# A change to a kernel

A Trainium2 kernel in raw Bass. Each change is traced through the code before it is run; then its result is given, and at the end why.

## The inputs

From the reference program:

~~~python
D_MODEL = 1024
BATCH = 1
SEQ = 256
DEPTH = 2
N_MIXERS = 3
N_HEADS = 8
HEAD_DIM = D_MODEL // N_HEADS
ROT_DIM = HEAD_DIM // 4
ROPE_THETA = 500000.0
MOBA_BLOCK = 256
MOBA_TOPK = 3
Q_CHUNK = 16
POOL_WINDOWS = (2, 4, 8, 16)
N_POOL_GROUPS = len(POOL_WINDOWS)
POOL_GROUP_DIM = D_MODEL // N_POOL_GROUPS
CONV_WIDTH = 3
D_FF = 4 * D_MODEL
NORM_EPS = 1e-6
NEG_INF = -1e30
CHUNK = 64
N_A_LAYERS = DEPTH // 2
N_B_LAYERS = DEPTH - N_A_LAYERS
MLA_HEADS = 8
Q_LORA = 384
KV_LORA = 256
NOPE_DIM = 128
ROPE_DIM = 64
V_DIM = 128
ROPE_THETA_2 = 10000.0
Q_BLOCK = 128
B_HEADS = 16
B_HEAD_DIM = 64
LEFT_CHUNKS = 8
BAND = (LEFT_CHUNKS + 1) * CHUNK
MAX_REL = 256
REL_TABLE = MAX_REL + CHUNK
D_FF_2 = -(-8 * D_MODEL // (3 * 256)) * 256
EPS = 1e-6
_drawn_inputs = setup_inputs
def setup_inputs(seed=0):
    out = dict(first_inputs(seed))
    for name, value in second_inputs(seed + 1).items():
        if name != "x":
            out[name + "_2"] = value
    return out
def setup_inputs(seed=0):
    import zlib
    import numpy as np
    out = dict(_drawn_inputs(seed))
    spreads = {}
    factors = {'norm_mix': 4.478, 'mla_g_q_2': 4.225, 'b_rel_table_2': 3.767}
    for name, (base, spread) in spreads.items():
        noise = np.random.default_rng([zlib.crc32(name.encode()), seed]).standard_normal(out[name].shape)
        drawn = base * np.exp(spread * noise) if base else spread * noise
        out[name] = __import__('jax').numpy.asarray(drawn.astype(out[name].dtype))
    for name, factor in factors.items():
        out[name] = (out[name] * factor).astype(out[name].dtype)
    return out
~~~

## The kernel

This version passes the check below. Parts that the changes do not touch are left out, as marked.

~~~python
from contextlib import ExitStack
import concourse.bass as bass
from concourse import mybir
F32 = mybir.dt.float32
F32R = mybir.dt.float32r
I32 = mybir.dt.int32
ALU = mybir.AluOpType
ACT = mybir.ActivationFunctionType
P = 128
T = 256
TT = T // P
D = 1024
KT = D // P
DFF1 = 4 * D
DFF2 = 2816
W = 2048
SLOTS = 4
HALF = 512
FC = 256
EPS = 1e-6
# ... lines 21 to 29 left out
H1, HD1, ROT1 = 8, 128, 16
QL, KVL, ROT2 = 384, 256, 32
REL = 320
C_IDENT = 0
# ... lines 34 to 36 left out
C_BAND = C_CHUNKED + T
C_ONES = C_BAND + 4 * 3 * P
NCONST = C_ONES + P
CHUNKS = []
def plan():
    def add(kind, n, width=W):
        first = len(CHUNKS)
# ... lines 44 to 46 left out
        first = len(CHUNKS)
# ... lines 48 to 54 left out
        first = len(CHUNKS)
# ... lines 56 to 61 left out
    at = {}
# ... lines 63 to 79 left out
AT = plan()
# ... lines 81 to 103 left out
NORMS = ["mix0", "mlp0", "mix1", "mlp1", "final", "pre0", "lora", "post0", "fpre0", "fpost0",
         "kvsrc", "post1", "fpre1", "fpost1"]
NORM = {name: i for i, name in enumerate(NORMS)}
def two_blocks(nc, a, out):
    with ExitStack() as ctx:
        def sb(name, shape, dt=F32):
            return ctx.enter_context(nc.sbuf_tensor(name, shape, dt))
        def sem(name):
            return ctx.enter_context(nc.semaphore(name))
# ... lines 113 to 116 left out
        xs = sb("xs", [P, TT, D])
        junk = sb("junk", [P, D])
        act_hi = sb("act_hi", [P, KT, T], F32R)
        act_lo = sb("act_lo", [P, KT, T], F32R)
        rows = sb("rows", [P, ROW_SLOTS, D])
        const = sb("const", [P, NCONST])
        arena = sb("arena", [P, 8192])
# ... lines 124 to 129 left out
        NA = ROT1 + ROT2
        ang = sb("ang", [P, TT, NA])
        turns = sb("turns", [P, TT, NA])
        red = sb("red", [P, TT, NA])
        red2 = sb("red2", [P, TT, NA])
        cos = sb("cos", [P, TT, NA])
# ... lines 136 to 148 stand in the diff
        relu = arena[:, 0:512]
        hf = arena[:, 512:1024]
        gate = arena[:, 1024:1536]
        bias = arena[:, 0:2048].rearrange("p (a n) -> p a n", a=8)
        probs = sb("probs", [P, 3, 3 * P])
        probsT = sb("probsT", [P, 2, 3 * P])
        V = xs
        V2 = arena[:, 2048:4096].rearrange("p (t n) -> p t n", t=TT)
        ident = const[:, C_IDENT:C_IDENT + P]
# ... lines 158 to 160 left out
        ps = ctx.enter_context(nc.psum_tensor("ps", [P, 8 * HALF], F32))
        def bank(b, lo=0, hi=HALF):
            return ps[:, b * HALF + lo:b * HALF + hi]
# ... lines 164 to 166 left out
        w_used = sem("w_used")
        row_loaded = [sem(f"row_loaded{s}") for s in range(ROW_SLOTS)]
        first_row_loaded = sem("first_row_loaded")
        row_used = sem("row_used")
# ... lines 171 to 182 left out
        x_ready = sem("x_ready")
        squares = sem("squares")
        var_ready = sem("var_ready")
        root_ready = sem("root_ready")
        xs_ready = sem("xs_ready")
        turned = sem("turned")
        act_hi_ready = sem("act_hi_ready")
        act_lo_ready = sem("act_lo_ready")
        acc_part = sem("acc_part")
        pool_part = sem("pool_part")
        scale_ready = sem("scale_ready")
# ... lines 194 to 196 left out
        qkv_v = sem("qkv_copied_dve")
        roped = sem("roped")
        heads_turned = sem("heads_turned")
# ... lines 200 to 211 stand in the diff
        kn_copied = sem("kn_copied")
        v_copied = sem("v_copied")
        kT_copied = sem("kT_copied")
        vs_copied = sem("vs_copied")
        qT_copied = sem("qT_copied")
        class Ffn:
            def __init__(self, name, first):
                self.first = first
                self.scaled = sem(name + "_scaled")
                self.act_done = sem(name + "_act_done")
                self.h_done = sem(name + "_h_done")
                self.hi_done = sem(name + "_hi_done")
                self.lo_done = sem(name + "_lo_done")
# ... lines 225 to 230 stand in the diff
                self.normed = sem(name + "_normed")
                self.p_turned = sem(name + "_p_turned")
                self.p_copied = sem(name + "_p_copied")
                self.mixed = sem(name + "_mixed")
                self.o_hi = sem(name + "_o_hi")
                self.o_lo = sem(name + "_o_lo")
        mlp = [Ffn("mlp0", AT["mlp0"]), Ffn("mlp1", AT["mlp1"])]
        ffn = [Ffn("ffn0", AT["ffn0"]), Ffn("ffn1", AT["ffn1"])]
# ... lines 239 to 244 stand in the diff
                "pre1": 7, "fpre1": 8}
        XSR = {"mix0": 0, "mlp0": 1, "mix1": 2, "mlp1": 3, "pre0": 4, "lora": 5, "fpre0": 6,
               "kvsrc": 7, "pre1": 8, "fpre1": 9}
        ACTN = {"mix0": 0, "mlp0": 1, "mix1": 2, "mlp1": 3, "pre0": 4, "lora": 5, "fpre0": 6,
                "kvsrc": 7, "pre1": 8, "fpre1": 9}
        ACC = {"wo": 0, "mlp0": 1, "mlp1": 2, "mwo": 3, "ffn0": 4, "bwo": 5, "ffn1": 6}
# ... lines 251 to 257 stand in the diff
            return h, t, slice(h * HALF, (h + 1) * HALF)
        def act_quarter(acts, name, p):
            h, t, _ = quarter(name, p)
            return acts[:, 4 * h:4 * h + 4, t * P:(t + 1) * P]
# ... lines 262 to 267 stand in the diff
        w_down1 = a["mlp_w_down"].rearrange("l (n k p) f -> l n p k f", p=P, k=2)
        w_gate2 = a["ffn_w_gate_2"].rearrange("l (k p) (n f) -> l n p k f", p=P, f=FC)
        w_up2 = a["ffn_w_up_2"].rearrange("l (k p) (n f) -> l n p k f", p=P, f=FC)
# ... lines 271 to 315 left out
        def row(name, lo=0, hi=D):
            return rows[:, ROW[name] % ROW_SLOTS, lo:hi]
        def wait_row(eng, name):
            if name == "mix0":
                eng.wait_ge(first_row_loaded, 16)
            else:
                eng.wait_ge(row_loaded[ROW[name] % ROW_SLOTS], ROW_LANDED[name])
# ... lines 323 to 397 left out
        BOTH = "both token tiles"
        def norm_stat(name, t, what, lo=0, hi=1):
            n = 2 * NORM[name]
            return stat[:, what, n:n + 2, 0] if t is BOTH else stat[:, what, n + t, lo:hi]
        def squares_after(name, t):
            n = 2 * NORM[name] + t + 1
            if NORM[name] > NORM["lora"]:
                n += 2
            elif name == "lora":
                n += t + 1
            return n
# ... lines 409 to 467 left out
        def _(act):
# ... lines 469 to 479 left out
            def hi_before(c):
                while cursor[0] < NCH and PREV[cursor[0]] < c:
                    hi_next()
# ... lines 483 to 486 left out
            def sum_squares(name, t, src, width, col=0):
                nc.scalar.activation(junk[:, col * HALF:col * HALF + width], src, ACT.Square,
                                     accum_out=norm_stat(name, t, 0, col, col + 1)).then_inc(squares, 1)
            def root(name, t, width=1):
                count = 2 if t is BOTH else 1
                act.wait_ge(var_ready, 2 * NORM[name] + (2 if t is BOTH else t + 1))
                nc.scalar.activation(norm_stat(name, t, 2, 0, width), norm_stat(name, t, 1, 0, width),
                                     ACT.Sqrt).then_inc(root_ready, count)
            def stats(name):
                for t in range(TT):
                    act.wait_ge(x_ready, x_done(name, t))
                    if t:
                        act.wait_ge(squares, squares_after(name, 0))
                    sum_squares(name, t, x[:, t, :], D)
                root(name, BOTH)
            def copy_turned(name):
                for p in range(4):
                    act.wait_ge(turned, 4 * TURN[name] + p + 1)
                    nc.scalar.activation(act_quarter(act_hi, name, p), bank(4 + p).rearrange("p (k t) -> p k t", t=P),
                                         ACT.Copy).then_inc(act_hi_ready, 1)
            def attention(at, w_o):
                pairs = at.heads == 16
                for h in range(at.heads + 3):
# ... lines 510 to 515 left out
                    if 0 <= g < at.heads and (not pairs or g % 2):
                        act.wait_ge(at.mixed, g + 1)
                        k = g // 2 if pairs else g
                        nc.scalar.activation(act_hi[:, k, :], bank(7, 0, T), ACT.Copy).then_inc(at.o_hi, 1)
                    if h < at.heads:
                        act.wait_ge(at.maxed, h + 1)
                        for t in range(TT):
# ... lines 523 to 529 stand in the diff
                        preload(ACT.Sqrt)
                    if due(cursor[0], w_o, h, at.heads):
                        hi_next()
            def mlp_layer(f, layer):
                n0 = f.first
                def head(i, first):
                    act.wait_ge(w_used, n0 + 1 if first else i * 2 + n0)
# ... lines 537 to 539 left out
                def tail(i, first, last=False):
                    act.wait_ge(f.h_done, i + 1)
                    if not first and not last:
                        act.wait_ge(w_used, i * 2 + (n0 + 1))
# ... lines 544 to 619 left out
            for b in range(4):
                act.wait_ge(pooled, b + 1)
                nc.scalar.activation(act_hi[:, 2 * b:2 * b + 2, :].rearrange("p k t -> p (k t)"), bank(4 + b),
                                     ACT.Copy).then_inc(act_hi_ready, 1)
            hi_before(AT["pool"])
            copy_turned("mlp1")
# ... lines 626 to 674 stand in the diff
            copy_turned("fpre0")
            stats("fpre0")
            preload(ACT.Silu)
            ffn_layer(ffn[0])
            hi_before(ffn[0].first + 32)
# ... lines 680 to 683 left out
            act.wait_ge(diagonal_ready, 2 * SPREAD["kvsrc"] + 2)
            for n in range(2):
                c = AT["kvv"] + 2 * n
                hi_before(c + 1)
                act.wait_ge(w_used, c + 2)
                nc.scalar.activation(V2[:, 0, n * HALF:(n + 1) * HALF], bank(2 * n), ACT.Copy,
                                     scale=norm_stat("kvsrc", 0, 6)).then_inc(vs_copied, 1)
# ... lines 691 to 701 left out
        def _(dve):
            cursor = [0]
            links = [0]
            def link(ins):
                links[0] += 1
                ins.then_inc(chain, 1)
                dve.wait_ge(chain, links[0])
# ... lines 709 to 712 left out
            def lo_before(c):
                while cursor[0] < NCH and PREV[cursor[0]] < c:
                    lo_next()
# ... lines 716 to 719 left out
            def mean_square(name, t, widths=(D,), before=None):
                dve.wait_ge(squares, squares_after(name, 1 if t is BOTH else t))
                for i, w in enumerate(widths):
                    ins = nc.vector.tensor_scalar(norm_stat(name, t, 1, i, i + 1), norm_stat(name, t, 0, i, i + 1),
                                                  norm_stat(before, t, 4) if before else 1.0 / w, EPS,
                                                  ALU.mult, ALU.add)
                ins.then_inc(var_ready, 2 if t is BOTH else 1)
# ... lines 727 to 742 left out
            def scaled(dst, src, name, t, gain, col=0):
                return nc.vector.scalar_tensor_tensor(out=dst, in0=src, scalar=norm_stat(name, t, 6, col, col + 1),
                                                      in1=gain, op0=ALU.mult, op1=ALU.mult)
            def norm(name):
                inverse_root(name, BOTH)
                wait_row(dve, name)
                for p in range(4):
                    h, t, cols = quarter(name, p)
# ... lines 751 to 764 left out
            def late_roots(name, square=False):
                inverse_root(name, BOTH)
                if square:
                    link(nc.vector.tensor_tensor(norm_stat(name, BOTH, 4), norm_stat(name, BOTH, 6),
                                                 norm_stat(name, BOTH, 6), ALU.mult))
                else:
                    dve.sem_inc(scale_ready, 2)
            def gained(name, p):
# ... lines 773 to 784 stand in the diff
                for p in range(4):
                    dve.wait_ge(act_hi_ready, 4 * ACTN[name] + p + 1)
                    nc.vector.tensor_tensor(act_quarter(act_lo, name, p), bank(4 + p).rearrange("p (k t) -> p k t", t=P),
                                            act_quarter(act_hi, name, p).bitcast(F32), ALU.subtract)\
                        .then_inc(act_lo_ready, 1)
            def residual(done, acc, scales=None, then=None):
                for p in range(4):
                    h, t, cols = quarter(then, p)
                    dve.wait_ge(*((acc_part, 3 * acc + p + 1) if p < 3 else (w_used, done)))
                    part = bank(2 * t + h)
                    if scales:
                        ins = nc.vector.scalar_tensor_tensor(out=x[:, t, cols], in0=part,
                                                             scalar=norm_stat(scales, t, 4),
                                                             in1=x[:, t, cols], op0=ALU.mult, op1=ALU.add)
                    else:
                        ins = nc.vector.tensor_tensor(x[:, t, cols], x[:, t, cols], part, ALU.add)
                    ins.then_inc(x_ready, 1)
                    if then:
                        gained(then, p)
            def post(name, before=None, then=None):
                wait_row(dve, name)
                for t in range(TT):
# ... lines 807 to 809 left out
                    for h in range(2):
                        cols = slice(h * HALF, (h + 1) * HALF)
# ... lines 812 to 817 left out
            def rope(src, dst, c, s, n, tmp):
                x1, x2 = src
                y1, y2 = dst
                nc.vector.tensor_tensor(tmp[0], x1, c, ALU.mult)
                nc.vector.tensor_tensor(tmp[1], x2, s, ALU.mult)
                nc.vector.tensor_tensor(tmp[2], x2, c, ALU.mult)
                link(nc.vector.tensor_tensor(tmp[3], x1, s, ALU.mult))
                nc.vector.tensor_tensor(y1, tmp[0], tmp[1], ALU.subtract)
                return nc.vector.tensor_tensor(y2, tmp[2], tmp[3], ALU.add)
            def attention(at, masks, w_o):
                pairs = at.heads == 16
                for h in range(at.heads + 4):
                    if h < at.heads:
# ... lines 831 to 833 left out
                        for t in range(TT):
                            lo, hi = (0, P) if t == 0 else (P, 3 * P)
                            ins = nc.vector.tensor_tensor_reduce(
# ... lines 837 to 844 stand in the diff
                        c = at.col + 2 * g
                        link(nc.vector.reciprocal(soft[:, 3, c:c + 2], soft[:, 2, c:c + 2]))
                        for t in range(TT):
                            lo, hi = (0, P) if t == 0 else (P, 3 * P)
                            ins = nc.vector.tensor_scalar(probs[:, g % 3, lo:hi], probs[:, g % 3, lo:hi],
# ... lines 850 to 852 left out
                    if 0 <= g < at.heads and (not pairs or g % 2):
                        k = g // 2 if pairs else g
                        dve.wait_ge(at.o_hi, k + 1)
                        nc.vector.tensor_tensor(act_lo[:, k, :], bank(7, 0, T), act_hi[:, k, :].bitcast(F32),
                                                ALU.subtract).then_inc(at.o_lo, 1)
                    if h and due(cursor[0], w_o, h - 1, at.heads):
                        lo_next()
            def hidden_lo(f, i, last=False):
                hi, lo = (last_hhi, last_hlo) if last else (hhi, hlo)
                dve.wait_ge(f.hi_done, i + 1)
# ... lines 863 to 869 stand in the diff
                    if not first:
                        dve.wait_ge(f.lo_done, i)
                    nc.vector.tensor_tensor(hf, relu, relu, ALU.mult).then_inc(f.h_done, 1)
                lo_before(n0)
# ... lines 874 to 876 left out
                with dve.Fori(0, (NM - 2) // 2) as n:
                    for u in range(2):
                        i = n * 2 + 1 + u
                        square(i)
                        for m in (3 + 2 * u + extra, 4 + 2 * u + extra):
# ... lines 882 to 887 stand in the diff
            def ffn_layer(f, name):
                n0 = f.first
                def scale_gate(i, value, first=False):
                    dve.wait_ge(w_used, value)
                    if not first:
                        dve.wait_ge(f.act_done, i)
                    nc.vector.tensor_tensor(by_token(gate), by_token(bank(4)), scales_2, ALU.mult)\
                        .then_inc(f.scaled, 1)
                def gated(i, value, first=False):
                    dve.wait_ge(f.act_done, i + 1)
                    dve.wait_ge(w_used, value)
                    if not first:
                        dve.wait_ge(f.lo_done, i)
                    nc.vector.tensor_tensor(hf, relu, bank(5), ALU.mult).then_inc(f.h_done, 1)
# ... lines 902 to 954 left out
            for n in range(6):
# ... lines 956 to 960 left out
                if n < 4:
                    dve.wait_ge(qkv_v, n + 1)
                    dve.wait_ge(qkv_a, n + 1)
                    v4 = qk_tok[:, :, n * HALF:(n + 1) * HALF].rearrange("p t (h d) -> p t h d", d=HD1)
                    halves = (v4[:, :, :, 0:ROT1], v4[:, :, :, ROT1:2 * ROT1])
                    tmp = [rope_tmp[:, q, 0:TT * 4 * ROT1].rearrange("p (t h d) -> p t h d", t=TT, d=ROT1)
# ... lines 967 to 979 left out
            for b in range(4):
                dve.wait_ge(act_hi_ready, 4 * ACTN["mix1"] + b + 1)
                nc.vector.tensor_tensor(act_lo[:, 2 * b:2 * b + 2, :].rearrange("p k t -> p (k t)"), bank(4 + b),
                                        act_hi[:, 2 * b:2 * b + 2, :].rearrange("p k t -> p (k t)").bitcast(F32),
                                        ALU.subtract).then_inc(act_lo_ready, 1)
            lo_before(AT["pool"])
            wait_row(dve, "pool_scale")
            for p in range(4):
                h, t, cols = quarter("mlp1", p)
                dve.wait_ge(*((pool_part, p + 1) if p < 3 else (w_used, AT["pool"] + 1)))
                link(nc.vector.tensor_tensor(xs[:, t, cols], bank(2 * t + h), row("pool_scale")[:, cols], ALU.mult))
                nc.vector.tensor_tensor(x[:, t, cols], x[:, t, cols], xs[:, t, cols], ALU.add).then_inc(x_ready, 1)
                gained("mlp1", p)
# ... lines 993 to 1063 stand in the diff
            split_turned("fpre0")
            diagonals("fpre0")
            ffn_layer(ffn[0], "fpre0")
            lo_before(ffn[0].first + 32)
# ... lines 1068 to 1070 left out
            dve.wait_ge(turned, 4 * TURN["kvsrc"] + 4)
# ... lines 1072 to 1074 left out
            for j in range(4):
                lo_before(AT["kvk"] + j)
                dve.wait_ge(w_used, AT["kvk"] + j + 1)
# ... lines 1078 to 1102 left out
        def _(pe):
            def wait_chunk(value):
                pe.wait_ge(lo_ready, value)
            def product(dst, left, right, start, stop, **kw):
                nc.tensor.matmul(dst, lhsT=left[0], rhs=right[0], start=start, stop=False, **kw)
                nc.tensor.matmul(dst, lhsT=left[0], rhs=right[1], start=False, stop=False, **kw)
                return nc.tensor.matmul(dst, lhsT=left[1], rhs=right[0], start=False, stop=stop, **kw)
            def slot(c):
                s = SLOT[c]
                return (whi[:, s, :], wlo[:, s, :])
            def cols(w, lo, hi):
# ... lines 1114 to 1123 stand in the diff
                    for k in range(k0, k1):
                        ins = nc.tensor.transpose(bank(4 + p, (k - k0) * P, (k - k0 + 1) * P),
                                                  xs[:, t, k * P:(k + 1) * P], ident)
                    ins.then_inc(turned, 1)
            def wait_acts(name, count=4):
                pe.wait_ge(act_lo_ready, 4 * ACTN[name] + count)
# ... lines 1130 to 1325 left out
            for n, (h, t) in enumerate(QUARTERS):
# ... lines 1327 to 1333 left out
                ins.then_inc(pool_part if n < 3 else w_used, 1)
# ... lines 1335 to 1337 left out
            for t in range(TT):
                for j in range(4):
                    c = AT["wa"] + j
                    wait_chunk(c + 1)
                    if j % 2 == 0:
# ... lines 1343 to 1395 stand in the diff
                    for k in range(2):
                        vals = tuple(w[:, k * D:(k + 1) * D].rearrange("p (h d) -> p h d", d=256)[:, :, 128:256]
# ... lines 1398 to 1405 stand in the diff
                nc.tensor.matmul(o, lhsT=qT[:, h, t * P:(t + 1) * P], rhs=kT[:, h, keys(t)], start=True, stop=False)
                lo = 64 * (h % 2)
                return nc.tensor.matmul(o, lhsT=qrT[lo:lo + 64, h // 2, t * P:(t + 1) * P],
                                        rhs=krT[lo:lo + 64, keys(t)], start=False, stop=True)
# ... lines 1410 to 1413 left out
            for j in range(4):
# ... lines 1415 to 1418 left out
                tiles_out(slot(c), 4 + j % 2, "kvsrc" if j == 0 else None).then_inc(w_used, 1)
# ... lines 1420 to 1438 left out
                tiles_out(slot(c), 4 + j % 2, "pre1" if j == 0 else None).then_inc(w_used, 1)
# ... lines 1440 to 1466 left out
        at = C_BAND + g * 3 * P
# ... lines 1468 to 1490 left out
~~~

## The check

Each version is built for the chip and then run in the instruction-level simulator with its race detector on. The run must end, and the outputs must be finite and agree with the reference within bounds. A version can fail by a data race, a semaphore race, a deadlock, NaN or inf, wrong values, a read of memory that it has not written, or a refusal by the build. The simulator fills memory that was never written with NaN and refuses most reads of bytes that still belong to an earlier tile.

## Change 1, to the kernel above

~~~diff
--- before.py
+++ after.py
@@ -136,13 +136,14 @@
         sin = sb("sin", [P, TT, NA])
         stat = sb("stat", [P, 7, 2 * len(NORMS), 2])
         scale_row = sb("scale_row", [P, T])
+        q_scale = sb("q_scale", [P, 2, TT])
         table = sb("table", [P, 10])
         soft = sb("soft", [P, 4, 2 * (8 + 8 + 16)])
         qk_tok = arena[:, 0:4096].rearrange("p (t n) -> p t n", t=TT)
         qT = arena[:, 4096:6144].rearrange("p (h t) -> p h t", t=T)
         kT = arena[:, 6144:8192].rearrange("p (h t) -> p h t", t=T)
         rope_tmp = junk[:, 0:1024].rearrange("p (a n) -> p a n", a=4)
-        lora = arena[:, 0:1408].rearrange("p (t n) -> p t n", t=TT)
+        key_row = arena[:, 0:512].rearrange("p (a t) -> p a t", a=2)
         qr_tok = arena[:, 1408:2432].rearrange("p (t n) -> p t n", t=TT)
         qrT = arena[:, 2432:3456].rearrange("p (h t) -> p h t", t=T)
         krT = arena[:, 3456:3712]
@@ -200,12 +201,13 @@
         heads_copied = sem("heads_copied")
         pooled = sem("pooled")
         acc_wa = sem("acc_wa")
-        lora_a = sem("lora_copied_act")
-        lora_v = sem("lora_copied_dve")
+        key_diagonals = sem("key_diagonals")
+        key_rows_made = sem("key_rows_made")
+        key_rows_copied = sem("key_rows_copied")
+        kr_scaled = sem("kr_scaled")
         kr_copied = sem("kr_copied")
         kr_roped = sem("kr_roped")
         qn_copied = sem("qn_copied")
-        qr_copied = sem("qr_copied")
         qr_turned = sem("qr_turned")
         qr_roped = sem("qr_roped")
         qrT_copied = sem("qrT_copied")
@@ -225,6 +227,7 @@
         class Attn:
             def __init__(self, name, heads, scale, first_col):
                 self.heads, self.scale, self.col = heads, scale, first_col
+                self.by_row = None
                 self.scored = sem(name + "_scored")
                 self.maxed = sem(name + "_maxed")
                 self.exped = sem(name + "_exped")
@@ -239,6 +242,7 @@
         moba = Attn("moba", 8, 128.0 ** -0.5, 0)
         mla = Attn("mla", 8, 192.0 ** -0.5, 16)
         chk = Attn("chk", 16, 64.0 ** -0.5, 32)
+        mla.by_row = q_scale
         XR = {"mix0": 0, "mlp0": 1, "mix1": 2, "mlp1": 3, "final": 4, "pre0": 5, "fpre0": 6,
               "kvsrc": 7, "pre1": 7, "fpre1": 8}
         TURN = {"mix0": 0, "mlp0": 1, "mlp1": 2, "pre0": 3, "lora": 4, "fpre0": 5, "kvsrc": 6,
@@ -251,7 +255,8 @@
         BY_QUARTERS = ("mlp0", "mix1", "mlp1", "final", "pre0")
         def x_done(name, t):
             return 4 * XR[name] + (3 + t if name in BY_QUARTERS else 2 * (t + 1))
-        BY_TILES = ("fpre0", "kvsrc", "pre1", "fpre1")
+        BY_TILES = ("lora", "fpre0", "kvsrc", "pre1", "fpre1")
+        TAKEN_AT = {"pre0": "final"}
         SPREAD = {"fpre0": 0, "kvsrc": 1, "fpre1": 2}
         def quarter(name, p):
             h, t = (p % 2, p // 2) if name in BY_TILES else (p // 2, p % 2)
@@ -262,6 +267,10 @@
         def by_token(ap):
             return ap.rearrange("p (f t) -> p f t", t=T)
         scales_2 = scale_row[:, :].unsqueeze(1).broadcast_to([P, 2, T])
+        key_scales_2 = key_row[:, 0, :].unsqueeze(1).broadcast_to([P, 2, T])
+        def lora_acc(t, lo, hi):
+            at = (2 * t + 1) * HALF - 352
+            return ps[:, at + lo:at + hi]
         block = ctx.enter_context(nc.Block())
         w_qkv = a["attn_w_qkv"][0].rearrange("(h k p) (n f) -> h n p k f", h=2, p=P, f=HALF)
         w_up1 = a["mlp_w_up"].rearrange("l (k p) (n f) -> l n p k f", p=P, f=FC)
@@ -523,7 +532,8 @@
                             lo, hi = (0, P) if t == 0 else (P, 3 * P)
                             c = at.col + 2 * h + t
                             nc.scalar.activation(probs[:, h % 3, lo:hi], probs[:, h % 3, lo:hi], ACT.Exp,
-                                                 bias=soft[:, 1, c:c + 1], scale=at.scale,
+                                                 bias=soft[:, 1, c:c + 1],
+                                                 scale=at.scale if at.by_row is None else at.by_row[:, 0, t:t + 1],
                                                  accum_out=soft[:, 2, c:c + 1])\
                                 .then_inc(at.exped, 1)
                     if h == at.heads - 1:
@@ -626,49 +636,64 @@
             stats("mlp1")
             mlp_layer(mlp[1], 1)
             hi_before(mlp[1].first + 31)
+            copy_turned("pre0")
+            hi_before(AT["wa"])
             stats("final")
-            copy_turned("pre0")
-            stats("pre0")
-            hi_before(AT["wa"])
-            act.wait_ge(scale_ready, 4)
-            act.wait_ge(acc_wa, 1)
-            nc.scalar.activation(lora[:, 0, :], ps[:, HALF - 352:HALF + 352], ACT.Copy, scale=norm_stat("pre0", 0, 6)).then_inc(lora_a, 1)
             for t in range(TT):
-                act.wait_ge(*((lora_v, 1) if t else (lora_a, 1)))
-                sum_squares("lora", t, lora[:, t, 0:QL], QL, 0)
-                sum_squares("lora", t, lora[:, t, QL:QL + KVL], KVL, 1)
-                root("lora", t, 2)
-                if t == 0:
-                    hi_before(AT["wa"] + 2)
+                act.wait_ge(x_ready, x_done("pre0", t))
+                act.wait_ge(squares, squares_after("pre0", t) - 1)
+                sum_squares("pre0", t, x[:, t, :], D)
+            root("pre0", 0)
+            root("pre0", 1)
+            def lora_squares(t):
+                act.wait_ge(xs_ready, 4 * XSR["lora"] + 2 * t + 2)
+                act.wait_ge(squares, squares_after("lora", t) - 2)
+                sum_squares("lora", t, lora_acc(t, 0, QL), QL, 0)
+                sum_squares("lora", t, lora_acc(t, QL, QL + KVL), KVL, 1)
+            def copy_lora(t):
+                act.wait_ge(turned, 4 * TURN["lora"] + 2 * t + 1)
+                nc.scalar.activation(act_hi[:, 0:4, t * P:(t + 1) * P],
+                                     bank(4 + 2 * t).rearrange("p (k t) -> p k t", t=P), ACT.Copy)\
+                    .then_inc(act_hi_ready, 1)
+                act.wait_ge(turned, 4 * TURN["lora"] + 2 * t + 2)
+                nc.scalar.activation(act_hi[:, 4, t * P:(t + 1) * P], bank(5 + 2 * t, 0, P), ACT.Copy)\
+                    .then_inc(act_hi_ready, 1)
+                nc.scalar.activation(krT[:, t * P:(t + 1) * P], bank(5 + 2 * t, P, 2 * P), ACT.Copy)\
+                    .then_inc(kr_copied, 1)
+            hi_before(AT["wa"] + 1)
+            copy_lora(0)
+            lora_squares(0)
+            hi_before(AT["wa"] + 2)
+            copy_lora(1)
+            lora_squares(1)
+            act.wait_ge(var_ready, 2 * NORM["lora"] + 2)
+            nc.scalar.activation(stat[:, 2, 2 * NORM["lora"]:2 * NORM["lora"] + 2, :],
+                                 stat[:, 1, 2 * NORM["lora"]:2 * NORM["lora"] + 2, :], ACT.Sqrt)\
+                .then_inc(root_ready, 2)
             preload(ACT.Exp)
-            for t in range(TT):
-                act.wait_ge(turned, 4 * TURN["lora"] + t + 1)
-                nc.scalar.activation(act_hi[:, 0:4, t * P:(t + 1) * P],
-                                     bank(4 + t).rearrange("p (k t) -> p k t", t=P), ACT.Copy)\
-                    .then_inc(act_hi_ready, 1)
-            for t in range(TT):
-                act.wait_ge(turned, 4 * TURN["lora"] + t + 3)
-                nc.scalar.activation(act_hi[:, 4, t * P:(t + 1) * P], bank(6 + t, 0, P), ACT.Copy)\
-                    .then_inc(act_hi_ready, 1)
-                nc.scalar.activation(krT[:, t * P:(t + 1) * P], bank(6 + t, P, 2 * P), ACT.Copy)\
-                    .then_inc(kr_copied, 1)
-            for j in range(2):
-                c = AT["uq"] + j
-                hi_before(c)
-                act.wait_ge(w_used, c + 1)
+            def copy_q(j, b0):
+                act.wait_ge(w_used, AT["uq"] + j + 1)
                 for b in range(2):
                     h = 4 * j + 2 * b
-                    nc.scalar.activation(qT[:, h:h + 2, :].rearrange("p h t -> p (h t)"), bank((0, 6)[j] + b),
+                    nc.scalar.activation(qT[:, h:h + 2, :].rearrange("p h t -> p (h t)"), bank(b0 + b),
                                          ACT.Copy).then_inc(qn_copied, 1)
+            def copy_values(j):
+                act.wait_ge(w_used, AT["ukv"] + j + 1)
+                for t in range(TT):
+                    nc.scalar.activation(V[:, t, j * HALF:(j + 1) * HALF], bank(2 + t), ACT.Copy,
+                                         scale=norm_stat("lora", t, 6, 1, 2)).then_inc(v_copied, 1)
+            hi_before(AT["uqr"])
+            hi_before(AT["uqr"] + 1)
+            copy_q(0, 2)
+            hi_before(AT["uq"] + 1)
+            copy_q(1, 6)
+            act.wait_ge(root_ready, 2 * NORM["lora"] + 2)
+            act.wait_ge(key_diagonals, 4)
+            copy_values(0)
             copy_qr(act, 0)
             copy_qr(act, 1)
-            for j in range(2):
-                c = AT["ukv"] + j
-                hi_before(c)
-                act.wait_ge(w_used, c + 1)
-                for b in range(2):
-                    nc.scalar.activation(kT[:, 4 * j + 2 * b:4 * j + 2 * b + 2, :].rearrange("p h t -> p (h t)"),
-                                         bank(b), ACT.Copy).then_inc(kn_copied, 1)
+            hi_before(AT["uq"] + 2)
+            copy_values(1)
             attention(mla, AT["mwo"])
             hi_before(AT["mwo"] + 2)
             post_stats(act, sum_squares, root, "post0", AT["mwo"] + 4, ACC["mwo"])
@@ -773,12 +798,14 @@
                 h, t, cols = quarter(name, p)
                 if p == 0:
                     wait_row(dve, name)
-                dve.wait_ge(x_ready, 4 * XR[name] + p + 1 if name in BY_QUARTERS + BY_TILES else x_done(name, t))
+                level = TAKEN_AT.get(name, name)
+                dve.wait_ge(x_ready, 4 * XR[level] + p + 1 if name in BY_QUARTERS + BY_TILES else x_done(name, t))
                 nc.vector.tensor_tensor(xs[:, t, cols], x[:, t, cols], row(name)[:, cols], ALU.mult)\
                     .then_inc(xs_ready, 1)
                 if p == 3:
                     dve.wait_ge(xs_ready, 4 * XSR[name] + 4)
-                    release_row()
+                    if name not in TAKEN_AT:
+                        release_row()
             def release_row():
                 dve.sem_inc(row_used, 1)
             def split_turned(name):
@@ -837,8 +864,12 @@
                                 probs[:, h % 3, lo:hi], bank(4 + h % 2, lo, hi), mask[t],
                                 1.0, MIN32, ALU.add, ALU.max, soft[:, 0, c + t:c + t + 1])
                         link(ins)
-                        nc.vector.tensor_scalar(soft[:, 1, c:c + 2], soft[:, 0, c:c + 2], -at.scale, None,
-                                                ALU.mult).then_inc(at.maxed, 1)
+                        if at.by_row is None:
+                            nc.vector.tensor_scalar(soft[:, 1, c:c + 2], soft[:, 0, c:c + 2], -at.scale, None,
+                                                    ALU.mult).then_inc(at.maxed, 1)
+                        else:
+                            nc.vector.tensor_tensor(soft[:, 1, c:c + 2], soft[:, 0, c:c + 2], at.by_row[:, 1, :],
+                                                    ALU.mult).then_inc(at.maxed, 1)
                     g = h - 1
                     if 0 <= g < at.heads:
                         dve.wait_ge(at.exped, 2 * g + 2)
@@ -863,7 +894,7 @@
                 nc.vector.tensor_tensor(lo[:, :, :].rearrange("p k t -> p (k t)"), hf,
                                         hi[:, :, :].rearrange("p k t -> p (k t)").bitcast(F32),
                                         ALU.subtract).then_inc(f.lo_done, 1)
-            def mlp_layer(f):
+            def mlp_layer(f, between=None):
                 n0 = f.first
                 def square(i, first=False):
                     dve.wait_ge(f.act_done, i + 1)
@@ -882,6 +913,8 @@
                             lo_part(SLOT[n0 + m], W, n * 4 + (n0 + m + 1))
                         hidden_lo(f, i)
                 cursor[0] = n0 + 31 + extra
+                if between:
+                    between()
                 square(NM - 1)
                 hidden_lo(f, NM - 1, True)
                 lo_before(n0 + 2 * (NM - 1))
@@ -993,71 +1026,117 @@
             release_row()
             split_turned("mlp1")
             late_roots("mlp1", square=True)
-            mlp_layer(mlp[1])
+            def both_gains():
+                wait_row(dve, "final")
+                wait_row(dve, "pre0")
+                link(nc.vector.tensor_tensor(row("pre0"), row("pre0"), row("final"), ALU.mult))
+            mlp_layer(mlp[1], both_gains)
             lo_before(mlp[1].first + 31)
-            residual(mlp[1].first + 32, ACC["mlp1"], "mlp1")
-            wait_row(dve, "final")
+            residual(mlp[1].first + 32, ACC["mlp1"], "mlp1", then="pre0")
+            split_turned("pre0")
+            lo_before(AT["wa"])
             inverse_root("final", BOTH)
+            link(nc.vector.tensor_tensor(norm_stat("final", BOTH, 4), norm_stat("final", BOTH, 6),
+                                         norm_stat("final", BOTH, 6), ALU.mult))
+            link(nc.vector.tensor_scalar(norm_stat("final", BOTH, 4), norm_stat("final", BOTH, 4), 1.0 / D, None,
+                                         ALU.mult))
             for p in range(4):
                 h, t, cols = quarter("pre0", p)
-                scaled(x[:, t, cols], x[:, t, cols], "final", t, row("final")[:, cols]).then_inc(x_ready, 1)
-                gained("pre0", p)
-            release_row()
-            split_turned("pre0")
-            late_roots("pre0")
-            lo_before(AT["wa"])
-            wait_row(dve, "lora")
+                nc.vector.tensor_tensor(x[:, t, cols], x[:, t, cols], row("final")[:, cols], ALU.mult)\
+                    .then_inc(x_ready, 1)
+            dve.wait_ge(x_ready, 4 * XR["pre0"] + 4)
+            dve.sem_inc(row_used, 2)
+            mean_square("pre0", 0, before="final")
+            mean_square("pre0", 1, before="final")
             for t in range(TT):
-                if t == 1:
-                    lo_before(AT["wa"] + 2)
-                    dve.wait_ge(w_used, AT["wa"] + 4)
-                    nc.vector.tensor_scalar(lora[:, 1, :], ps[:, D + HALF - 352:D + HALF + 352],
-                                            norm_stat("pre0", 1, 6), None, ALU.mult).then_inc(lora_v, 1)
-                dve.wait_ge(*((lora_v, 1) if t else (lora_a, 1)))
-                inverse_root("lora", t, (QL, KVL))
-                scaled(xs[:, t, 0:QL], lora[:, t, 0:QL], "lora", t, row("lora", 0, QL), 0)
-                link(scaled(xs[:, t, QL:QL + KVL], lora[:, t, QL:QL + KVL], "lora", t, row("lora", QL, QL + KVL), 1))
-                if t == 1:
-                    dve.sem_inc(xs_ready, 1)
+                inverse_root("pre0", t, mean=False, before="final")
+                link(nc.vector.tensor_tensor(norm_stat("pre0", t, 4, 0, 1), norm_stat("pre0", t, 6),
+                                             norm_stat("pre0", t, 6), ALU.mult))
+                link(nc.vector.tensor_scalar(norm_stat("pre0", t, 4, 1, 2), norm_stat("pre0", t, 4, 0, 1), 1.0 / KVL,
+                                             None, ALU.mult))
+                link(nc.vector.tensor_scalar(norm_stat("pre0", t, 4, 0, 1), norm_stat("pre0", t, 4, 0, 1), 1.0 / QL,
+                                             None, ALU.mult))
+            for t in range(TT):
+                link(nc.vector.tensor_scalar(x[:, t, :], x[:, t, :], norm_stat("final", t, 6), None, ALU.mult))
+            def lora_gained(t):
+                nc.vector.tensor_tensor(xs[:, t, 0:QL + KVL], lora_acc(t, 0, QL + KVL), row("lora", 0, QL + KVL),
+                                        ALU.mult).then_inc(xs_ready, 1)
                 k0 = QL + KVL
                 tmp = [junk[:, D - (q + 1) * ROT2:D - q * ROT2] for q in range(4)]
-                link(rope((lora[:, t, k0:k0 + ROT2], lora[:, t, k0 + ROT2:k0 + 2 * ROT2]),
+                link(rope((lora_acc(t, k0, k0 + ROT2), lora_acc(t, k0 + ROT2, k0 + 2 * ROT2)),
                           (xs[:, t, k0:k0 + ROT2], xs[:, t, k0 + ROT2:k0 + 2 * ROT2]),
                           cos[:, t, ROT1:NA], sin[:, t, ROT1:NA], ROT2, tmp))
-                nc.vector.tensor_copy(xs[:, t, k0 + 64:k0 + 128], xs[:, t, k0:k0 + 64])\
-                    .then_inc(xs_ready, 1 if t == 0 else 2)
+                nc.vector.tensor_copy(xs[:, t, k0 + 64:k0 + 128], xs[:, t, k0:k0 + 64]).then_inc(xs_ready, 1)
+            def split_lora(t):
+                for p, (k0, k1) in ((2 * t, (0, 4)), (2 * t + 1, (4, 5))):
+                    dve.wait_ge(act_hi_ready, 4 * ACTN["lora"] + p + 1)
+                    if k1 == 5:
+                        dve.wait_ge(kr_copied, t + 1)
+                    nc.vector.tensor_tensor(
+                        act_lo[:, k0:k1, t * P:(t + 1) * P],
+                        bank(4 + p, 0, (k1 - k0) * P).rearrange("p (k t) -> p k t", t=P),
+                        act_hi[:, k0:k1, t * P:(t + 1) * P].bitcast(F32), ALU.subtract)\
+                        .then_inc(act_lo_ready, 1)
+            wait_row(dve, "lora")
+            dve.wait_ge(acc_wa, 1)
+            lora_gained(0)
+            lo_before(AT["wa"] + 1)
+            split_lora(0)
+            lo_before(AT["wa"] + 2)
+            dve.wait_ge(w_used, AT["wa"] + 4)
+            lora_gained(1)
+            dve.wait_ge(xs_ready, 4 * XSR["lora"] + 4)
             release_row()
-            for p in range(4):
-                h, t, _ = quarter("lora", p)
-                k0, k1 = (4, 5) if h else (0, 4)
-                dve.wait_ge(act_hi_ready, 4 * ACTN["lora"] + p + 1)
-                if h:
-                    dve.wait_ge(kr_copied, t + 1)
-                nc.vector.tensor_tensor(
-                    act_lo[:, k0:k1, t * P:(t + 1) * P],
-                    bank(4 + p, 0, (k1 - k0) * P).rearrange("p (k t) -> p k t", t=P),
-                    act_hi[:, k0:k1, t * P:(t + 1) * P].bitcast(F32), ALU.subtract)\
-                    .then_inc(act_lo_ready, 1)
+            split_lora(1)
+            def lora_stat(k):
+                return stat[:, k, 2 * NORM["lora"]:2 * NORM["lora"] + 2, :]
+            dve.wait_ge(squares, squares_after("lora", 1))
+            link(nc.vector.tensor_tensor(lora_stat(1), lora_stat(0),
+                                         stat[:, 4, 2 * NORM["pre0"]:2 * NORM["pre0"] + 2, :], ALU.mult))
+            nc.vector.tensor_scalar(lora_stat(1), lora_stat(1), EPS, None, ALU.add).then_inc(var_ready, 2)
             lo_before(AT["uqr"])
+            dve.wait_ge(root_ready, 2 * NORM["lora"] + 2)
+            link(nc.vector.reciprocal(lora_stat(3), lora_stat(2)))
+            link(nc.vector.tensor_tensor(lora_stat(4), lora_stat(3), lora_stat(3), ALU.mult))
+            link(nc.vector.tensor_tensor(lora_stat(5), lora_stat(4), lora_stat(1), ALU.mult))
+            link(nc.vector.tensor_scalar(lora_stat(5), lora_stat(5), -0.5, 1.5, ALU.mult, ALU.add))
+            link(nc.vector.tensor_tensor(lora_stat(5), lora_stat(5), lora_stat(3), ALU.mult))
+            for t in range(TT):
+                ins = nc.vector.tensor_scalar(norm_stat("lora", t, 6, 0, 2), norm_stat("lora", t, 5, 0, 2),
+                                              norm_stat("pre0", t, 6), None, ALU.mult)
+            link(ins)
+            nc.vector.tensor_scalar(q_scale[:, 0, :], norm_stat("lora", BOTH, 6), mla.scale, None, ALU.mult)
+            nc.vector.tensor_scalar(q_scale[:, 1, :], norm_stat("lora", BOTH, 6), -mla.scale, None, ALU.mult)
+            for t in range(TT):
+                nc.vector.tensor_scalar(probs[:, t, 0:P], ident, norm_stat("lora", t, 6, 1, 2), None, ALU.mult)\
+                    .then_inc(key_diagonals, 1)
+                nc.vector.tensor_scalar(probs[:, t, P:2 * P], ident, norm_stat("pre0", t, 6), None, ALU.mult)\
+                    .then_inc(key_diagonals, 1)
+            def rope_queries(t):
+                v4 = qr_tok[:, t, :].rearrange("p (h d) -> p h d", d=64)
+                u4 = bank(t).rearrange("p (h d) -> p h d", d=64)
+                tmp = [rope_tmp[:, q, :].rearrange("p (h d) -> p h d", d=ROT2) for q in range(4)]
+                link(rope((u4[:, :, 0:ROT2], u4[:, :, ROT2:64]), (v4[:, :, 0:ROT2], v4[:, :, ROT2:64]),
+                          cos[:, t, ROT1:NA].unsqueeze(1).broadcast_to([P, 8, ROT2]),
+                          sin[:, t, ROT1:NA].unsqueeze(1).broadcast_to([P, 8, ROT2]), ROT2, tmp))
             dve.wait_ge(w_used, AT["uqr"] + 1)
-            for t in range(TT):
-                link(nc.vector.tensor_copy(qr_tok[:, t, :], bank(2 + t)))
-            dve.sem_inc(qr_copied, 1)
-            lo_before(AT["uq"])
-            for t in range(TT):
-                v4 = qr_tok[:, t, :].rearrange("p (h d) -> p h d", d=64)
-                halves = (v4[:, :, 0:ROT2], v4[:, :, ROT2:64])
-                tmp = [rope_tmp[:, q, :].rearrange("p (h d) -> p h d", d=ROT2) for q in range(4)]
-                link(rope(halves, halves, cos[:, t, ROT1:NA].unsqueeze(1).broadcast_to([P, 8, ROT2]),
-                          sin[:, t, ROT1:NA].unsqueeze(1).broadcast_to([P, 8, ROT2]), ROT2, tmp))
+            rope_queries(0)
+            lo_before(AT["uqr"] + 1)
+            rope_queries(1)
             dve.sem_inc(qr_roped, 1)
+            dve.wait_ge(key_rows_made, 1)
+            nc.vector.tensor_copy(key_row[:, :, :].rearrange("p a t -> p (a t)"), bank(5))\
+                .then_inc(key_rows_copied, 1)
             lo_before(AT["uq"] + 1)
+            dve.wait_ge(key_rows_copied, 1)
+            nc.vector.tensor_tensor(krT, krT, key_row[:, 1, :], ALU.mult).then_inc(kr_scaled, 1)
             for j in range(2):
-                c = AT["ukv"] + j
-                lo_before(c)
-                dve.wait_ge(w_used, c + 1)
-                for t in range(TT):
-                    nc.vector.tensor_copy(V[:, t, j * HALF:(j + 1) * HALF], bank(2 + t)).then_inc(v_copied, 1)
+                dve.wait_ge(w_used, AT["ukv"] + j + 1)
+                for b in range(2):
+                    nc.vector.tensor_tensor(kT[:, 4 * j + 2 * b:4 * j + 2 * b + 2, :], by_token(bank(6 * j + b)),
+                                            key_scales_2, ALU.mult).then_inc(kn_copied, 1)
+                if j == 0:
+                    lo_before(AT["uq"] + 2)
             attention(mla, lambda h: (chunked[:, P:T], chunked), AT["mwo"])
             lo_before(AT["mwo"] + 2)
             post("post0", None, "fpre0")
@@ -1114,10 +1193,10 @@
                 return (w[0][:, lo:hi], w[1][:, lo:hi])
             def acts(k, lo=0, hi=T):
                 return (act_hi[:, k, lo:hi], act_lo[:, k, lo:hi])
-            def turn(name, blocks=((0, 4), (4, 8))):
+            def turn(name, blocks=((0, 4), (4, 8)), parts=range(4)):
                 if name == "mix0":
                     pe.wait_ge(const_loaded, 16)
-                for p in range(4):
+                for p in parts:
                     h, t, _ = quarter(name, p)
                     pe.wait_ge(xs_ready, 4 * XSR[name] + p + 1)
                     k0, k1 = blocks[h]
@@ -1343,53 +1422,53 @@
                         wait_acts("pre0", 2 + j)
                     for k in range(2):
                         for b, (lo, hi) in enumerate(((0, 352), (352, 704))):
-                            at = (2 * t + 1) * HALF + (b - 1) * 352
-                            ins = product(ps[:, at:at + 352], acts(2 * j + k, t * P, (t + 1) * P),
+                            ins = product(lora_acc(t, lo, hi), acts(2 * j + k, t * P, (t + 1) * P),
                                           cols(slot(c), k * 704 + lo, k * 704 + hi),
                                           start=j == 0 and k == 0, stop=j == 3 and k == 1, skip_group_check=True)
                     if t == 1:
                         ins.then_inc(w_used, 1)
+                        if j == 1:
+                            turn("lora", blocks=((0, 4), (4, 6)), parts=(0, 1))
                 if t == 0:
                     ins.then_inc(acc_wa, 1)
-            turn("lora", blocks=((0, 4), (4, 6)))
-            wait_acts("lora")
-            pe.wait_ge(kr_copied, 2)
-            pe.wait_ge(lora_a, 1)
-            pe.wait_ge(lora_v, 1)
+            turn("lora", blocks=((0, 4), (4, 6)), parts=(2, 3))
             c = AT["uqr"]
             wait_chunk(c + 1)
+            pe.wait_ge(squares, squares_after("lora", 0))
             for t in range(TT):
+                wait_acts("lora", 2 * t + 2)
                 for k in range(3):
-                    ins = product(bank(2 + t), acts(k, t * P, (t + 1) * P),
+                    ins = product(bank(t), acts(k, t * P, (t + 1) * P),
                                   cols(slot(c), k * HALF, (k + 1) * HALF), start=k == 0, stop=k == 2)
             ins.then_inc(w_used, 1)
+            pe.wait_ge(kr_copied, 2)
+            pe.wait_ge(squares, squares_after("lora", 1))
             for j in range(2):
                 c = AT["uq"] + j
                 wait_chunk(c + 1)
                 for h in range(4):
                     for k in range(3):
                         at = k * HALF + h * P
-                        ins = product(bank((0, 6)[j] + h // 2, (h % 2) * T, (h % 2 + 1) * T),
+                        ins = product(bank((2, 6)[j] + h // 2, (h % 2) * T, (h % 2 + 1) * T),
                                       cols(slot(c), at, at + P), acts(k), start=k == 0, stop=k == 2)
                 ins.then_inc(w_used, 1)
+            pe.wait_ge(key_diagonals, 4)
+            for n in range(2):
+                for t in range(TT):
+                    ins = nc.tensor.matmul(bank(5, n * T + t * P, n * T + (t + 1) * P),
+                                           lhsT=const[:, C_ONES:C_ONES + P], rhs=probs[:, t, n * P:(n + 1) * P],
+                                           start=True, stop=True)
+            ins.then_inc(key_rows_made, 1)
             pe.wait_ge(qr_roped, 1)
-            for j in range(4):
-                for t in range(TT):
-                    ins = nc.tensor.transpose(bank(4 + j // 2, (j % 2) * T + t * P, (j % 2) * T + (t + 1) * P),
-                                              qr_tok[:, t, j * P:(j + 1) * P], ident)
-                if j % 2:
-                    ins.then_inc(qr_turned, 1)
             for j in range(2):
                 c = AT["ukv"] + j
                 wait_chunk(c + 1)
-                pe.wait_ge(qn_copied, 2)
-                pe.wait_ge(qr_copied, 1)
+                pe.wait_ge(qn_copied, 2 * j + 2)
                 if j:
-                    pe.wait_ge(kn_copied, 2)
                     pe.wait_ge(v_copied, 2)
                 for h in range(4):
                     for k in range(2):
-                        product(bank(h // 2, (h % 2) * T, (h % 2 + 1) * T),
+                        product(bank(6 * j + h // 2, (h % 2) * T, (h % 2 + 1) * T),
                                 cols(slot(c), k * D + h * 256, k * D + h * 256 + 128), acts(3 + k),
                                 start=k == 0, stop=k == 1)
                 for t in range(TT):
@@ -1398,8 +1477,17 @@
                                      for w in slot(c))
                         ins = product(bank(2 + t), acts(3 + k, t * P, (t + 1) * P), vals, start=k == 0, stop=k == 1)
                 ins.then_inc(w_used, 1)
-            pe.wait_ge(qn_copied, 4)
+                if j == 0:
+                    pe.wait_ge(key_rows_copied, 1)
+                    for q in range(4):
+                        for t in range(TT):
+                            ins = nc.tensor.transpose(
+                                bank(4 + q // 2, (q % 2) * T + t * P, (q % 2) * T + (t + 1) * P),
+                                qr_tok[:, t, q * P:(q + 1) * P], ident)
+                        if q % 2:
+                            ins.then_inc(qr_turned, 1)
             pe.wait_ge(qrT_copied, 2)
+            pe.wait_ge(kr_scaled, 1)
             pe.wait_ge(kn_copied, 4)
             pe.wait_ge(v_copied, 4)
             def mla_score(h, t, o):
~~~

### Trace

**Step 1.** Hunks in order.
- Allocations: `q_scale` (16 bytes per partition) is added and `key_row` (arena 0:512) replaces `lora`.
- Semaphores: three go, four come, plus `mla.by_row`.
- Counts: "lora" joins `BY_TILES`; `TAKEN_AT`, `key_scales_2` and `lora_acc` are new.
- ACT: Exp takes a per-partition scale; the section from `pre0` to mla is rewritten.
- DVE: `gained` takes its level from "final"; `mlp_layer` gets `between`; gain products, late scales, key rows and kT copies are new.
- PE: `turn` takes `parts`; uqr moves to banks 0,1, uq to 2,3 and 6,7, key rows to bank 5, and ukv keys to 0,1 and 6,7.

**Step 2.** Geometry of `lora_acc`: t=0 starts at 512-352=160 and ends at 864, in banks 0,1; t=1 is 1184..1888, in banks 2,3. The products cover 160..512 and 512..864, so neither crosses a bank. `key_row` ends at 512, below `qr_tok` at 1408. krT at 3456:3712 is apart from qrT, which ends at 3456. `q_scale` adds 16 bytes of data per partition; the total cannot be formed from the printed lines.

**Step 3.** Can the early `gained("pre0", p)` overtake the residual? `XR["final"]`=4, so it waits for x_ready 17..20, exactly the residual's increments. Quarter order for "pre0" and for None is the same, so the acc_part mapping is unchanged. Could wa t=0 overwrite banks 1 and 3 before the residual reads them? Turning quarter 3 waits for xs_ready 4*4+4, which follows the residual read of bank 3. The call `turn("pre0")` itself is in omitted lines; `copy_turned("pre0")` needs its four increments.

**Step 4.** The gain row. `both_gains` waits for both rows and links the product before `gained`. The old code also held "final" and "pre0" together, so two slots are enough. `gained` skips its release, and `sem_inc(row_used, 2)` comes after x_ready 24 and after the xs_ready wait. A row load queued behind last-chunk loads could make the earlier wait circular; the loader is left out, so this stays unproved.

**Step 5.** Counts for final and pre0. ACT squares for final reach 10; pre0 waits for 10 then 11, and reaches 12. x_done("pre0",t) is 23 and 24, which cover (h0,t0), (h0,t1), (h1,t0), then the last quarter. var_ready goes 10, 11, 12 by two `mean_square` calls, both before `inverse_root`, while ACT performs both squares before `root("pre0",0)`. No cycle. The mean is sum*r_final²/D, with stat 4 linked beforehand. The body of `inverse_root` is omitted, including `mean` and `before`; if `before` multiplies stat 6, pre0 gets r_final*r_pre, which the later lines need. The final x scaling follows both root waits, so ACT has finished reading x.

**Step 6.** lora tile 0. PE posts acc_wa. DVE multiplies, ropes and copies, taking xs_ready from 20 to 22. Each rope operation has one PSUM and one SBUF input. PE turns parts 0,1 into banks 4,5 after t=1, j=1. ACT overwrites act_hi columns 0:128 although wa is unfinished: is that a race? The remaining products use `t * P:(t + 1) * P` with t=1, columns 128:256, and the t=0 matmuls precede the transposes; TensorE completes matmuls in order. `split_lora(0)` writes the same safe half of act_lo, and for bank 5 it waits for kr_copied 1.

**Step 7.** Squares on PSUM. `lora_squares(0)` waits for xs_ready 22, given after the rope link, so DVE has left banks 0,1 while PE writes 2,3. The Trainium skill's PSUM page makes two engines on one bank and quadrant a collision, and these accesses are apart. squares_after("lora") is 14 and 16; the waits before are 12 and 14. Junk: ACT writes 0:384 and 512:768, and rope temporaries lie in 896:1024. `rope_queries` uses all of junk only after squares 16.

**Step 8.** Chunk order, taken as wa, uqr, uq, ukv. Chunk slots freed by wa 0 and 1 are requested at wa+1 and wa+2; PE posts both before it stops for `turn(parts=(0,1))`. That turn needs only acc_wa and DVE. ACT then does copy, squares, the next hi; DVE does its lo after gained(0). After tile 1, DVE posts var_ready 14 before `lo_before(AT["uqr"])`, and ACT needs that value before it splits those chunks. The cycle does not form.

**Step 9.** Lora scales. stat 4 of pre0 becomes r²/QL and r²/KVL, each linked. The add of EPS is unlinked, but its next DVE reader waits on root_ready, which follows var_ready. The Newton chain is linked at each use. stat 6 = r_lora*r_final*r_pre; q_scale holds ±mla.scale times column 0. Query nope and rope parts share this factor, and RoPE is linear, so using it in Exp and in the row maximum agrees. kT takes column 1 and krT takes only r_final*r_pre, as an unnormalised rope key should. V takes column 1.

**Step 10.** Banks from uqr onward. Bank 0/1 writes wait for squares 14 and act_lo, so all tile 0 readers are done. uq into 2,3 waits for squares 16; DVE finished before xs_ready 24. Banks 6,7 are free through kr_copied 2 and wait_acts 4. The key rows in bank 5 follow the split of bank 5. Their rhs, probs, is guarded by key_diagonals 4; ones times a diagonal gives a row on every partition, with columns n*256+t*128 matching `key_row`.

**Step 11.** ukv j=0 overwrites banks 0,1 after qr_roped and 2,3 after qn_copied 2. Query transposes into 4,5 wait for key_rows_copied. j=1 needs qn_copied 4 and v_copied 2 and uses 6,7 for keys, so DVE may still read 0,1. V aliases xs; ACT writes it after ukv, behind all turns. krT scaling is waited by kr_scaled before scores.

**Step 12.** Late waits: ACT `hi_before(AT["uq"] + 2)` follows `copy_qr`, whose source needs ukv 0 and key_rows_copied. DVE posts the latter before blocking in `lo_before(AT["uq"] + 2)`. ukv 1's chunk is split at uqr+1, earlier on both engines. No loop remains. The removed `late_roots("pre0")` drops two scale_ready increments together with the wait for 4; later waits, if any, lie in omitted lines.

**Step 13.** No printed line gives a fault. Riskiest is the overwrite of the lora accumulators and act columns, closed by `pe.wait_ge(squares, squares_after("lora", 0))` and by the t column split. Residual risk is the row loader and the hidden `inverse_root`. The forecast is a pass.

Verdict before the run: it passes the check (chance of passing: 82 in 100).

### Result

The version passed the check. It also gave the right result on a Trainium2 chip.

## Why change 1 passed

A near version failed with a data race:

~~~text
PsumBankConflict: PSUM bank conflict (core 0): DVE READ(ps) and the earlier Activation READ(ps) both use PSUM bank 0, partitions 0-31, and nothing orders them: the earlier instruction is Activation instruction #238 and engine DVE is only synchronized with Activation instructions through #237.
Prior Instruction I-892 : ACT Activation wait:S[squares]>=12 out=[dt.float32@junk_set:[[1024, 128], [1, 384]], dt.float32@stat_set+24:[[392, 128], [1, 1]]] in=[dt.float32@ps_set+160:[[4096, 128], [1, 384]], 0, 1, 0] func=ActivationFunctionType.Square  update:S[squares]++1
[cut]
~~~

From that version to this one:

~~~diff
--- before.py
+++ after.py
@@ -647,4 +647,5 @@
             root("pre0", 1)
             def lora_squares(t):
+                act.wait_ge(xs_ready, 4 * XSR["lora"] + 2 * t + 2)
                 act.wait_ge(squares, squares_after("lora", t) - 2)
                 sum_squares("lora", t, lora_acc(t, 0, QL), QL, 0)
@@ -660,12 +661,10 @@
                 nc.scalar.activation(krT[:, t * P:(t + 1) * P], bank(5 + 2 * t, P, 2 * P), ACT.Copy)\
                     .then_inc(kr_copied, 1)
-            act.wait_ge(acc_wa, 1)
-            lora_squares(0)
             hi_before(AT["wa"] + 1)
             copy_lora(0)
+            lora_squares(0)
             hi_before(AT["wa"] + 2)
-            act.wait_ge(w_used, AT["wa"] + 4)
+            copy_lora(1)
             lora_squares(1)
-            copy_lora(1)
             act.wait_ge(var_ready, 2 * NORM["lora"] + 2)
             nc.scalar.activation(stat[:, 2, 2 * NORM["lora"]:2 * NORM["lora"] + 2, :],
@@ -1072,4 +1071,6 @@
                 for p, (k0, k1) in ((2 * t, (0, 4)), (2 * t + 1, (4, 5))):
                     dve.wait_ge(act_hi_ready, 4 * ACTN["lora"] + p + 1)
+                    if k1 == 5:
+                        dve.wait_ge(kr_copied, t + 1)
                     nc.vector.tensor_tensor(
                         act_lo[:, k0:k1, t * P:(t + 1) * P],
~~~

The fragile place is the lora accumulator in PSUM. ACT squares it with `sum_squares("lora", t, lora_acc(t, 0, QL), QL, 0)`, and DVE multiplies and ropes it in `lora_gained(t)`. Both engines only read, but the Trainium skill's PSUM page counts reads against reads in one bank and quadrant as a collision.

The near version's ACT waited only for `acc_wa` and for squares 12. DVE's `lora_gained(0)` also starts at `acc_wa`, so nothing ordered the two. The message names the ACT Square at `ps_set+160` with 384 columns, which begins in bank 0, and reports the conflict in that bank. The DVE reader is not named; it is likely the first multiply in `lora_gained(0)`.

Here `act.wait_ge(xs_ready, 4 * XSR["lora"] + 2 * t + 2)` asks for 22 and 24. The second increment of each tile comes from the `tensor_copy` after the linked rope, so DVE has finished with banks 0,1 or 2,3. `copy_lora(t)` now also comes first, and its `turned` waits follow PE's own xs_ready waits of 22 and 24. PE reuses those banks only after squares 14 and 16.

The message and the PSUM page agree on the rule. The near version on a chip is not run.

The trace in hindsight. Step 7 decided it: squares wait for xs_ready 22, so DVE has left banks 0,1. Step 13 calls another access riskiest, PE's later overwrite; the near failure was the shared read of step 7.

Two statements are false. Step 3 asks whether "wa t=0 overwrite banks 1 and 3"; t=0 covers 160..863, banks 0 and 1, and bank 3 belongs to t=1, as step 2 computed. Step 6 says that each rope operation has one PSUM and one SBUF input; that holds for the four multiplies only, since the final subtract and add read `tmp[0]` to `tmp[3]`, both inputs in SBUF.

Steps 3, 4, 5, 8 and 12 leaned partly on left-out lines: the `turn("pre0")` call, the row loader, `inverse_root`, `PREV` and the chunk order, and later scale_ready waits. The pass settles these doubts for the run made: no deadlock, and values within bounds.

To carry over. When a change lets two engines read one PSUM accumulator directly, check that a wait orders the two reads by bank and quadrant; waiting for the matmul that filled it does not.
